# A change to a kernel

A Trainium2 kernel in Tile. Each change is traced through the code before it is run; then its result is given, and at the end why.

## The inputs

From the reference program:

~~~python
D_MODEL = 1024
BATCH = 1
SEQ = 256
DEPTH = 2
CTX_LEN = 256
GRID_W = 64
EPS = 1e-6
ROPE_BASE = 10000.0
BLOCK = 128
A_HEADS = 4
A_QK = 32
A_V = 2 * A_QK
A_W = A_HEADS * A_V
B_HEADS = 6
B_KV = 2
B_HD = 64
WINDOW = 128
B_W = B_HEADS * B_HD
C_HEADS = 4
C_DK = 48
C_DV = 96
C_GATE_RANK = 16
C_GATE_NORM = 16.0
C_CHUNK = 64
C_W = C_HEADS * C_DV
MIX_W = A_W + B_W + C_W
A_QK_W = A_HEADS * 2 * A_QK
B_KV_W = B_KV * B_HD
C_QK_W = C_HEADS * C_DK
IN_SIZES = (A_QK_W, A_QK_W, A_W, B_W, B_KV_W, B_KV_W, C_QK_W, C_QK_W, C_W, C_W, 2 * C_GATE_RANK)
IN_W = 2 * A_QK_W + A_W + B_W + 2 * B_KV_W + 2 * C_QK_W + 2 * C_W + 2 * C_GATE_RANK
D_FF = 2816
N_EXPERTS = 8
TOP_K = 2
D_FF_EXPERT = 3584
kernel_name = 'hybrid_diffattn_swa_gla_moe_prefix_trunk'
_drawn_inputs = setup_inputs
def setup_inputs(seed: int = 0) -> dict:
    key = jax.random.key(seed)
    ks = jax.random.split(key, 26)
    f32 = jnp.float32
    n_dense = (DEPTH + 1) // 2
    n_moe = DEPTH // 2
    def nrm(k, shape, fan_in, gain=1.0):
        return jax.random.normal(k, shape, f32) * (gain * fan_in ** -0.5)
    def gain(k, shape):
        return 1.0 + 0.05 * jax.random.normal(k, shape, f32)
    return {
        'x': jax.random.normal(ks[0], (BATCH, SEQ, D_MODEL), f32),
        'c': jax.random.normal(ks[1], (BATCH, D_MODEL), f32),
        'ctx': jax.random.normal(ks[2], (BATCH, CTX_LEN, D_MODEL), f32),
        'c_ctx': jax.random.normal(ks[3], (D_MODEL,), f32),
        'norm1_g': gain(ks[4], (DEPTH, D_MODEL)),
        'norm2_g': gain(ks[5], (DEPTH, D_MODEL)),
        'ada_w': nrm(ks[6], (DEPTH, D_MODEL, 6 * D_MODEL), D_MODEL, 0.5),
        'ada_b': 0.02 * jax.random.normal(ks[7], (DEPTH, 6 * D_MODEL), f32),
        'w_in': nrm(ks[8], (DEPTH, D_MODEL, IN_W), D_MODEL),
        'w_out': nrm(ks[9], (DEPTH, MIX_W, D_MODEL), MIX_W),
        'a_lambda': 0.1 * jax.random.normal(ks[10], (DEPTH, 4, A_QK), f32),
        'a_norm_g': gain(ks[11], (DEPTH, A_V)),
        'b_sink': jax.random.normal(ks[12], (DEPTH, B_HEADS), f32),
        'c_gate_w2': nrm(ks[13], (DEPTH, 2, C_GATE_RANK, C_HEADS * C_DK), C_GATE_RANK),
        'c_gate_b': 1.0 + 0.1 * jax.random.normal(ks[14], (DEPTH, 2, C_HEADS * C_DK), f32),
        'c_norm_g': gain(ks[15], (DEPTH, C_DV)),
        'ffn_w_gate': nrm(ks[16], (n_dense, D_MODEL, D_FF), D_MODEL),
        'ffn_w_up': nrm(ks[17], (n_dense, D_MODEL, D_FF), D_MODEL),
        'ffn_w_down': nrm(ks[18], (n_dense, D_FF, D_MODEL), D_FF),
        'moe_router': nrm(ks[19], (n_moe, D_MODEL, N_EXPERTS), D_MODEL),
        'moe_w_gate': nrm(ks[20], (n_moe, N_EXPERTS, D_MODEL, D_FF_EXPERT), D_MODEL),
        'moe_w_up': nrm(ks[21], (n_moe, N_EXPERTS, D_MODEL, D_FF_EXPERT), D_MODEL),
        'moe_w_down': nrm(ks[22], (n_moe, N_EXPERTS, D_FF_EXPERT, D_MODEL), D_FF_EXPERT),
        'final_g': gain(ks[23], (D_MODEL,)),
    }
def setup_inputs(seed=0):
    import zlib
    import numpy as np
    out = dict(_drawn_inputs(seed))
    spreads = {}
    factors = {'a_lambda': 4.475, 'a_norm_g': 4.74, 'b_sink': 8.0, 'c_gate_b': 5.132, 'c_norm_g': 5.649}
    for name, (base, spread) in spreads.items():
        noise = np.random.default_rng([zlib.crc32(name.encode()), seed]).standard_normal(out[name].shape)
        drawn = base * np.exp(spread * noise) if base else spread * noise
        out[name] = jnp.asarray(drawn.astype(out[name].dtype))
    for name, factor in factors.items():
        out[name] = (out[name] * factor).astype(out[name].dtype)
    return out
~~~

## The kernel

This version passes the check below. Parts that the changes do not touch are left out, as marked.

~~~python
import itertools
import math
from contextlib import ExitStack
import numpy as np
import concourse.bass as bass
import concourse.tile as tile
from concourse import mybir
from concourse._compat import with_exitstack
F32 = mybir.dt.float32
F32R = mybir.dt.float32r
BF = mybir.dt.bfloat16
I32 = mybir.dt.int32
U32 = mybir.dt.uint32
AF = mybir.ActivationFunctionType
OP = mybir.AluOpType
AX = mybir.AxisListType
PSUM = bass.MemoryType.PSUM
# ... lines 18 to 26 left out
def _const_arrays():
# ... lines 28 to 35 left out
    row = np.repeat(np.arange(4, dtype=f), 64)
    col = np.tile(np.arange(64, dtype=f), 4)
    for nm, dim in (("A", 32), ("B", 64)):
# ... lines 39 to 63 left out
    c["mask"] = np.stack([s <= t, s >= t], 1).reshape(128, 256).astype(f)
# ... lines 65 to 73 left out
    return cols, np.ascontiguousarray(np.concatenate([v.astype(f) for v in c.values()], 1))
CCOL, CARR = _const_arrays()
LEAD = 2
class Plan:
    LATENCY = {"PE": 0.2, "DMA": 1.5, "none": 0.0}
# ... lines 79 to 82 left out
    def add(self, engine, us, f, after=(), rank=0.0, take=(), give=(), order=()):
        after = [a for a in after if a is not None] + [self.last[n] for n in order if n in self.last]
        self.ops.append((engine, us, f, after, rank, take, give))
        for n in order:
            self.last[n] = len(self.ops) - 1
        return len(self.ops) - 1
    def release(self, after, rings):
        return self.add("none", 0.0, lambda: None, after, 0.0, (), rings)
    def lag(self, a, engine):
        e = self.ops[a][0]
        return self.LATENCY.get(e, 0.13) if e != engine or e == "DVE" else 0.0
    def run(self):
# ... lines 95 to 102 left out
        while ready:
            best = None
            for i, t in ready.items():
                engine, us, f, after, rank, take, give = self.ops[i]
                if engine != "none":
                    t = max(t, clock.get(engine, 0.0))
# ... lines 109 to 137 left out
        return max(ends.values())
# ... lines 139 to 143 left out
def trunk(ctx: ExitStack, tc: tile.TileContext, A, out, dbg=None):
# ... lines 145 to 147 left out
    small = ctx.enter_context(tc.tile_pool(name="small", bufs=4))
# ... lines 149 to 153 left out
    pc = phase.enter_context(tc.tile_pool(name="pconst", bufs=1))
    k2 = phase.enter_context(tc.tile_pool(name="k2", bufs=1))
    def P2(nm="big"):
        return ps.tile([128, 2, 512], F32, name=nm, tag="big", bufs=2)
    def P1(shape=(128, 512), nm="sm"):
        return ps.tile(list(shape), F32, name=nm, tag="sm", bufs=4)
# ... lines 160 to 163 left out
    def acc4(n=4, kind=None):
        if kind == "single":
            return [P1(nm="acc") for _ in range(n)]
        b = P2("acc2")
        a = [b[:, 0, :], b[:, 1, :]]
        if n > 2:
# ... lines 170 to 172 left out
            else:
                a += [P1(nm="acc") for _ in range(n - 2)]
        return a
    act = nc.scalar.activation
    tt = nc.vector.tensor_tensor
    ts = nc.vector.tensor_scalar
    stt = nc.vector.scalar_tensor_tensor
    mm = nc.tensor.matmul
# ... lines 181 to 183 left out
        if nm in dbg:
# ... lines 185 to 188 left out
    cst2 = pc.tile([128, nmid - nearly], F32)
# ... lines 190 to 200 left out
    def rsqrt_steps(get, scale, nm):
        w = []
        def begin():
            dst, src = get()
# ... lines 205 to 217 left out
    def rsqrt(dst, src, scale, nm, between=None):
# ... lines 219 to 225 left out
    add = plan.add
    ppar = pc.tile([128, 144], F32)
# ... lines 228 to 230 left out
    sil = pc.tile([128, KD, 32], F32)
# ... lines 232 to 234 left out
    def start():
# ... lines 236 to 249 left out
        def turned(i, h):
            w[i, h] = P1(nm="xtp")
# ... lines 252 to 259 left out
        def rows(nm, n, o):
            def transposed():
                w["p" + nm] = P1(nm="ppt")
# ... lines 263 to 277 left out
        a = add("PE", 0.1, f, [const, dma], -30, ["sm"], ["work"])
# ... lines 279 to 283 left out
        sums = [add("ACT", 1.04, lambda i=i: squared(i), [x[i // 2]], -20, ["b16"] if i == 0 else ()) for i in range(4)]
        copies, turns = [], []
        for i in range(4):
            for h in range(2):
                a = add("PE", 0.6, lambda i=i, h=h: turned(i, h), [x[i // 2], const], -20, ["sm"])
# ... lines 289 to 291 left out
        a = add("PE", 0.1, f, [const, r], -20, ["sm"], ["work"])
# ... lines 293 to 295 left out
    def rsqrt_ops(get, scale, nm, after, rank, give=()):
        begin, root, newton = rsqrt_steps(get, scale, nm)
# ... lines 298 to 300 left out
    def parts(make, n, after, rank, take=(), give=(), order=()):
# ... lines 302 to 312 left out
        def __init__(self, load, us, nk, n, rank, views, pieces=None, rings=("hi", "lo"), after=(), load_rank=None):
# ... lines 314 to 331 left out
    def ada(l, b0, nb, rings, rank, after=()):
        w = {"raw": []}
        n = nb * 128
        per = KD // len(rings)
# ... lines 336 to 345 left out
        def products(i):
            if i == 0:
                w["pm"] = P1(nm="adap")
# ... lines 349 to 354 left out
        def turned():
            w["pt"] = P1((128, nb, 4, 32), nm="adat")
# ... lines 357 to 362 left out
        a = add("PE", n * 0.002, lambda: products(0), [loads[(len(rings) - 1) // 2], have_c], rank, ["sm"])
        a = add("PE", n * 0.002, lambda: products(1), [a, *have], rank)
        a = add("ACT", act_us(n), rows, [a], rank, ["work"], ["sm", *rings])
        a = add("PE", 0.11 * nb, turned, [a], rank, ["sm"], ["work"])
# ... lines 367 to 384 left out
    def squares(k, t0, t1, after, rank, place=None):
# ... lines 386 to 406 left out
    class Norm:
# ... lines 408 to 413 left out
        def bank(self, nm, cols):
            if self.shared is None:
                return P1((128, self.nt * cols), nm=nm)
            if nm not in self.shared:
                self.shared[nm] = P1((128, 4 * cols), nm=nm)
            return self.shared[nm][:, self.t0 // 128 * cols:self.t1 // 128 * cols]
        def stats(self):
# ... lines 421 to 425 left out
            for i in range(self.nt):
                c = slice(i * 128, (i + 1) * 128)
# ... lines 428 to 433 left out
            self.pr = self.bank("nrb", 128)
            for i in range(self.nt):
                mm(self.pr[:, i * 128:(i + 1) * 128], self.r[:, i:i + 1].to_broadcast([128, 128]), ident, start=True, stop=True)
        def in_halves(self, k):
            for j, half in enumerate(self.halves):
                s = 1 - half
                yield slice(half * 256, half * 256 + 256), slice(j * 256, j * 256 + 256), self.a[:, k, s:s + 1], self.sh[:, k, s:s + 1]
        def shifted(self, k, o):
            act(o, self.x[k].rearrange("p (t c) -> p t c", t=2), AF.Identity, bias=self.sh[:, k, 0:1])
        def gained(self, k):
            self.x[k] = self.work("xn")[:, :self.t1 - self.t0]
            for o, i, gain, _ in self.in_halves(k):
                stt(self.x[k][:, i], xT[:, k, o], gain, self.pr[:, i], op0=OP.mult, op1=OP.mult)
        def high(self, k, hi):
            for o, i, _, shift in self.in_halves(k):
                act(hi[:, k, o], self.x[k][:, i], AF.Identity, bias=shift)
        def low(self, k, hi, lo):
            for o, i, _, shift in self.in_halves(k):
                stt(lo[:, k, o], self.x[k][:, i], shift, hi[:, k, o], op0=OP.add, op1=OP.subtract)
    def norm_mod(l, sec_sc, g, sec_sh, after, rank, lead=None):
        a = consts.tile([128, KD, 2], F32, name=f"a{sec_sc}_{l}")
        t, tiles, shared = {}, {}, {}
        gains = {}
        def gain(k):
            stt(a[:, k:k + 2], mods[l][:, sec_sc * 8 + k:sec_sc * 8 + k + 2, :], 1.0, g[:, k:k + 2, None].to_broadcast([128, 2, 2]),
                op0=OP.add, op1=OP.mult)
        for k in range(0, KD, 2):
            gains[k] = gains[k + 1] = add("DVE", 0.08, lambda k=k: gain(k), [mod[l, sec_sc * 8 + k], mod[l, sec_sc * 8 + k + 1]], rank)
        def places():
            for x in ("hi", "lo"):
                t[x] = k16.tile([128, KD, 512], F32R, name="h" + x, tag="b16", bufs=2)
        one = len(after) == 1
        last = None
        for half, before in enumerate(after):
            n = Norm(a, l, sec_sh, (0, 1) if one else (half,), lambda nm: K2(nm=nm), shared)
            c = n.t1 - n.t0
            if "rows" in sumsq:
                n.stats()
                b = None
            else:
                b = add("PE", 0.75, n.stats, before, rank, ["sm"] if half == 0 else (), ["work"] * (1 + half))
            b = rsqrt_ops(n.for_root, 1.0 / D, "nr", [b] + list(before), rank, ["sm"] if half == 1 else ())
            b = add("PE", c * 0.0017, n.spread, [b], rank, ["sm"] if half == 0 else ())
            if half == 0:
                first = add("none", 0.0, places, [b], rank, ["b16", "b16"])
            scaled = []
            for k in range(KD):
                r = (rank + half / 10 if lead is None or half or k > LEAD else lead) + k / 100
                x = add("DVE", len(n.halves) * 0.4, lambda n=n, k=k: n.gained(k), [b, gains[k]], r, ["work"])
                scaled.append(x)
                x = add("ACT", len(n.halves) * 0.4, lambda n=n, k=k: n.high(k, t["hi"]), [x, first, mod[l, sec_sh * 8 + k]], r)
                tiles[half, k] = add("DVE", len(n.halves) * 0.4, lambda n=n, k=k: n.low(k, t["hi"], t["lo"]), [x], r, (),
                                     ["work"])
        plan.release(scaled, ["sm"])
        return t, tiles
    def wsplit(raw, shape):
        n = shape[1] * shape[2]
        hi = ring.tile([128, 2048], F32R, name="whi", tag="hi", bufs=2)[:, :n].rearrange("p (k f) -> p k f", k=shape[1])
        lo = ring.tile([128, 2048], F32R, name="wlo", tag="lo", bufs=2)[:, :n].rearrange("p (k f) -> p k f", k=shape[1])
        split(hi, lo, raw)
        return hi, lo
    def w_cols(src, segs, hk):
        cols = sum(n for _, n in segs)
        raw = wraw(4, cols)
        o = 0
        for s0, n in segs:
            nc.sync.dma_start(out=raw[:, :, o:o + n], in_=src[hk * 512:(hk + 1) * 512, s0:s0 + n]
                              .rearrange("(k p) f -> p k f", p=128))
            o += n
        return raw
    def mm3(o, lh, ll, rh, rl, start, stop):
        mm(o, lh, rh, start=start, stop=False)
        mm(o, lh, rl, start=False, stop=False)
        mm(o, ll, rh, start=False, stop=stop)
    def gated(l, kk, p, halves):
        for half in halves:
            s = slice(half * 256, half * 256 + 256)
            stt(xT[:, kk, s], p[:, s], mods[l][:, 16 + kk, 1 - half:2 - half], xT[:, kk, s], op0=OP.mult, op1=OP.add)
    wm = K2((128, 256), nm="wm")
    identb = pc.tile([128, 128], BF)
# ... lines 514 to 519 stand in the diff
        att_bufs.append(a_t)
    pdma = nc.gpsimd.dma_start
    def bcast(src, ap):
        return bass.AP(tensor=src.tensor, offset=src.offset, ap=[[0, 128]] + ap)
    def layer_params_load(l, d):
        lp = K2((128, 4, 32), nm="lp")
        pdma(out=lp, in_=bcast(A["a_lambda"][l], [[32, 4], [1, 32]]))
        ng = pc.tile([128, 1], F32, name=f"ang{l}")
        for h in range(2):
            pdma(out=ng[h * 64:(h + 1) * 64, :], in_=A["a_norm_g"][l].rearrange("(p o) -> p o", o=1))
        skr = small.tile([128, 2, 3], F32, name="skr", bufs=1)
        pdma(out=skr, in_=bcast(A["b_sink"][l], [[3, 2], [1, 3]]))
        gb = pc.tile([128, 384], F32, name="gb", tag="gb")
        nc.sync.dma_start(out=gb, in_=bcast(A["c_gate_b"][l], [[1, 384]]))
        cn = pc.tile([128, 4, 96], F32, name="cng", tag="cng")
        nc.sync.dma_start(out=cn, in_=bcast(A["c_norm_g"][l], [[0, 4], [1, 96]]))
        w2 = pc.tile([128, 384], F32, name="w2pad", tag="w2pad")
        nc.gpsimd.memset(w2, 0.0)
        pdma(out=w2[48:64, 0:192], in_=A["c_gate_w2"][l, 0])
        pdma(out=w2[112:128, 192:384], in_=A["c_gate_w2"][l, 1])
        d.update(ang=ng, gb=gb, cng=cn, w2=w2)
        return {"lp": lp, "skr": skr}
    def layer_params(l, d, raw):
        pr = K2((128, 2, 32), nm="lpp")
        tt(pr, raw["lp"][:, 0:4:2, :], raw["lp"][:, 1:4:2, :], op=OP.mult)
        sm = small.tile([128, 2], F32, name="lps", bufs=1)
        nc.vector.tensor_reduce(sm, pr, axis=AX.X, op=OP.add)
        act(sm, sm, AF.Exp)
        nl = pc.tile([128, 1], F32, name=f"neglam{l}")
        stt(nl, sm[:, 1:2], LAM_INIT[l], sm[:, 0:1], op0=OP.subtract, op1=OP.subtract)
        ts(d["ang"], d["ang"], 1.0 - LAM_INIT[l], None, op0=OP.mult)
        sk = pc.tile([128, 3, 2], F32, name=f"sink{l}")
        nc.vector.tensor_copy(sk.rearrange("p t j -> p j t"), raw["skr"])
        nsk = pc.tile([128, 3, 2], F32, name=f"nsink{l}")
        ts(nsk, sk, -1.0, None, op0=OP.mult)
        d.update(neglam=nl, sink=sk, nsink=nsk)
    def new_hl():
        wh = ring.tile([128, 2048], F32R, name="whi", tag="hi", bufs=2)
        wl = ring.tile([128, 2048], F32R, name="wlo", tag="lo", bufs=2)
        return wh, wl
    def accumulators(kinds):
        a = {}
        def at(j):
            if j not in a:
                if kinds[j] == "sm":
                    a[j] = P1(nm="acc")
                else:
                    b = P2("acc2")
                    a[j], a[j + 1] = b[:, 0, :], b[:, 1, :]
            return a[j]
        take, give, mate, first = [], [], [], False
        for j, x in enumerate(kinds):
            first = x == "big" and not first
            take.append([x] if x == "sm" or first else [])
            give.append([x] if x == "sm" or not first or j + 1 == len(kinds) else [])
            mate.append(j if x == "sm" else min(j + 1, len(kinds) - 1) if first else j - 1)
        return at, take, give, mate
    def group(weights, n_out, one, us, rank, take, korder=False, needs=lambda j, kk: ()):
        last, base = {}, 0
        for w in weights:
            todo = [(j, k) for j in range(n_out) for k in range(len(w.ready))]
            if korder:
                todo.sort(key=lambda v: v[1])
            for i, (j, k) in enumerate(todo):
                new, end = j not in last, i == len(todo) - 1
                after = [w.ready[k], *needs(j, base + k)]
                if not new:
                    after.append(last[j])
                elif not take[j]:
                    after.append(last[j - 1])
                if end:
                    after += list(last.values())
                last[j] = add("PE", us(j), lambda j=j, kk=base + k, w=w, k=k: one(j, kk, w, k), after, rank,
                              take[j] if new else (), w.rings if end else (), ["big"] if new and "big" in take[j] else ())
            base += len(w.ready)
        return last
    def group_halves(weights, starts, one, ranks, take, tiles):
        last = {}
        rows = [(w, k) for w in weights for k in range(len(w.ready))]
        for half in range(2):
            for kk, (w, k) in enumerate(rows):
                todo = [j for j, t0 in enumerate(starts) if t0 < half * 256 + 256]
                for j in todo:
# ... lines 603 to 608 left out
                    if end:
                        after += list(last.values())
                    last[j] = add("PE", 0.33, lambda j=j, kk=kk, w=w, k=k, half=half: one(j, kk, w, k, slice(half * 256, half * 256 + 256)),
# ... lines 612 to 614 left out
    def weights_C(l, hk, rank, load_rank=None):
# ... lines 616 to 631 left out
    def weights_down(c, g, k0, kn, rank, own=False):
# ... lines 633 to 642 left out
    def mixing(l, base, t, tiles, wC, started=None):
# ... lines 644 to 647 left out
        T, done = {}, {}
# ... lines 649 to 651 left out
        def finish(outs, at, ends, give, mate, rank):
            a = None
            for j, (nm, i, off, t0) in enumerate(outs):
                def copy(j=j, nm=nm, i=i, t0=t0):
                    T[nm, i] = KT(nm=nm + str(i))
                    copy_act(T[nm, i][:, t0:], at(j)[:, t0:])
                a = done[nm, i] = add("ACT", act_us(TOK - t0), copy, [ends[j], ends[mate[j]], a], rank, ["long"], give[j])
        def dmajor(ws, outs, rank, korder=False):
# ... lines 660 to 667 left out
            return list(ends.values())
        def tmajor(ws, nm, ts_, fin, rank):
            at, take, give, mate = accumulators(["big"] * len(ts_))
            def one(j, kk, w, k):
                p, s = at(j)[:, :384], slice(ts_[j] * 128, ts_[j] * 128 + 128)
# ... lines 673 to 679 left out
            return list(ends.values())
        def copied(nm, i, p, after, give, rank):
            def copy():
                T[nm, i] = KT((128, 384), nm=nm + str(i))
                copy_act(T[nm, i], p())
            done[nm, i] = add("ACT", act_us(384), copy, after, rank, ["long"], give)
            return done[nm, i]
        def silu_r(nm, i, p, after, give, rank):
            w = {}
            def begin():
                T[nm, i] = KT((128, 384), nm=nm + str(i))
# ... lines 691 to 695 left out
            a = add("DVE", 0.48, lambda: tt(T[nm, i], p(), w["e"], op=OP.mult), [a], rank, (), ["work", *give])
            done[nm, i] = add("DVE", 0.48, lambda: tt(T[nm, i], T[nm, i], d["cng"].rearrange("p h f -> p (h f)"), op=OP.mult),
# ... lines 698 to 703 left out
        a = add("Pool", 6.5, params_load, [params_free.get(l - 1), None if started else wC[1].loaded], base + 60, ["work"])
# ... lines 705 to 707 left out
        mask = C("mask").rearrange("p (d t) -> p d t", d=2).bitcast(U32)
        mix, S = {}, {}
        G = {}
        uses = {i: [] for i in range(4)}
        state = {}
        turn = {}
        def prepC(i, rank, after=()):
            s = slice(i * 128, (i + 1) * 128)
            need = i in qts
            w = {}
            def gates():
                w["p"] = P1(nm="gp")[:, :384]
                mm(w["p"], T["qC", 0][:, s], d["w2"], start=True, stop=True)
# ... lines 721 to 729 left out
            def logs():
                for dr in range(2):
                    v = [t_[:, 192 * dr:192 * dr + 192].rearrange("p (h f) -> p h f", h=4) for t_ in (w["x"], w["ab"])]
                    stt(w["lg"][:, dr, :, :48], v[0], 0.0, v[1], op0=OP.min, op1=OP.subtract)
            def to_end():
                w["pe"] = P1(nm="peC")[:, :384].rearrange("p (d f) -> p d f", d=2)
                for dr in range(2):
                    mm(w["pe"][:, dr, :].rearrange("p (h f) -> p h f", h=4), mend[:, dr, :], w["lg"][:, dr, :, :48],
                       start=True, stop=True)
            def ends_():
                G["ke", i] = K2((128, 2, 192), nm="ekC")
                act(G["ke", i], w["pe"], AF.Exp)
            def keys_():
                w["pk"] = P1((128, 4, 64), nm="pkC")
                for pr in range(2):
                    nc.tensor.transpose(w["pk"][:, 2 * pr:2 * pr + 2, :].rearrange("p a b -> p (a b)"), T["kC", pr][:, s], ident)
            def weighted():
                for dr in range(2):
                    v = G["ke", i][:, dr].rearrange("p (h f) -> p h f", h=4)
                    tt(v, w["pk"][:, :, :48], v, op=OP.mult)
            a = add("PE", 0.66, gates, [done["qC", 0], done["params"], *after], rank, ["sm"])
# ... lines 751 to 757 left out
            e = add("PE", 0.66, to_end, [a], rank, ["sm"])
            b = add("ACT", 0.38, ends_, [e], rank, ["work"], ["sm"])
            k = add("PE", 0.22, keys_, [done["kC", 0], done["kC", 1], e], rank, ["sm"])
            done["ke", i] = add("DVE", 0.55, weighted, [b, k], rank, (), ["sm"])
            used = [k]
            for pr in range(2):
                def decays(pr=pr):
                    w["pb", pr] = P1(nm="pbC")[:, :260].rearrange("p (d t) -> p d t", d=2)
                    for dr in range(2):
                        mm(w["pb", pr][:, dr, :], w["lg"][:, dr, 2 * pr:2 * pr + 2, :].rearrange("p h f -> p (h f)"),
                           mcum[:, dr, :], start=True, stop=True)
                def queries_(pr=pr):
                    w["qk", pr] = K2((128, 4, 128), nm="qkC")
                    G["qd", i, pr], G["ki", i, pr] = w["qk", pr][:, 0:2], w["qk", pr][:, 2:4]
                    act(G["qd", i, pr], w["pb", pr][:, :, :128], AF.Exp)
                def decay(pr=pr):
                    G["dec", i, pr] = small.tile([128, 2, 2], F32, name="dcC", bufs=8)
                    act(G["dec", i, pr], w["pb", pr][:, :, 128:130], AF.Exp)
                def scaled_q(pr=pr):
                    qd = G["qd", i, pr]
                    stt(qd, qd, DK ** -0.5, T["qC", pr][:, None, s].to_broadcast([128, 2, 128]), op0=OP.mult, op1=OP.mult)
                def scaled_k(pr=pr):
                    ki = G["ki", i, pr]
                    tt(ki, ki, T["kC", pr][:, None, s].to_broadcast([128, 2, 128]), op=OP.mult)
                a = add("PE", 0.45, decays, [logs_, e], rank + pr * 0.1, ["sm"], ["work"] if pr == 1 else ())
                b = []
                if need:
                    x = add("ACT", 0.28, queries_, [a], rank + pr * 0.1, ["work"])
                    used.append(add("DVE", 0.36, scaled_q, [x, done["qC", pr]], rank + pr * 0.1))
                    y = add("ACT", 0.28, lambda pr=pr: act(G["ki", i, pr], w["pb", pr][:, :, :128], AF.Exp, scale=-1.0), [x],
                            rank + pr * 0.1)
                    used.append(add("DVE", 0.36, scaled_k, [y, done["kC", pr]], rank + pr * 0.1))
                    done["qk", i, pr] = used[-2:]
                    b = [y]
                done["dec", i, pr] = add("ACT", 0.06, decay, [a, *b], rank + pr * 0.1, (), ["sm"])
            done["prep", i] = used
            return logs_
        def step(dr, i, rank, first=False, update=True):
            own = not first and i in qts
            if own and ("Sp", i) not in done:
                def place():
                    G["Sp", i] = k2.tile([128, 2, 2, 2, 96], F32, name="spC", tag="sp", bufs=2)
                    nc.gpsimd.memset(G["Sp", i], 0.0)
                done["Sp", i] = add("Pool", 0.7, place, [state.get((dr, 0))], rank, ["sp"])
            for pr in range(2):
                w = {}
                def entry(pr=pr):
                    for hh in range(2):
                        r = slice(64 * hh, 64 * hh + 48)
                        ts(G["Sp", i][r, pr, dr, hh, :], G["S"][r, pr, dr, :], G["dec", i, pr][r, dr, 1:2], None, op0=OP.mult)
                def outer(pr=pr, w=w):
                    w["pu"] = P1((128, 96), nm="puC")
                    for hh in range(2):
                        r, h = slice(64 * hh, 64 * hh + 48), 2 * pr + hh
                        mm(w["pu"][r, :], G["ke", i][:, dr, 48 * h:48 * h + 48], T["vC", i][:, 96 * h:96 * h + 96],
                           start=True, stop=True)
                def taken(pr=pr, w=w):
                    for hh in range(2):
                        r = slice(64 * hh, 64 * hh + 48)
                        s = G["S"][r, pr, dr, :]
                        if first:
                            nc.vector.tensor_copy(s, w["pu"][r, :])
                        else:
                            stt(s, s, G["dec", i, pr][r, dr, 0:1], w["pu"][r, :], op0=OP.mult, op1=OP.add)
                before = state.get((dr, pr))
                if own:
                    before = add("DVE", 0.37, entry, [before, done["dec", i, pr], done["Sp", i]], rank)
                    done.setdefault(("entry", i), []).append(before)
                if update:
                    a = add("PE", 0.17, outer, [done["ke", i], done["vC", i], turn.get((dr, pr))], rank, ["sm"])
                    turn[dr, pr] = a
                    uses[i].append(a)
                    state[dr, pr] = add("DVE", 0.46, taken, [a, before, done["dec", i, pr], done["S"]], rank, (), ["sm"])
        def outC(i, have, rank):
            w = {}
            prev = None
            for pr in range(2):
                def inter(pr=pr):
                    if pr == 0:
                        w["po"] = P1(nm="poC")[:, :384]
                    for n, dr in enumerate(have):
                        mm(w["po"][:, 192 * pr:192 * pr + 192], G["qd", i, pr][:, dr, :],
# ... lines 840 to 860 stand in the diff
                copy_act(w["t"], w["po"].rearrange("p (h f) -> p h f", h=4))
            def squared():
                w["sq"] = K2((128, 4, 96), nm="sqC")
                act(w["sq"], w["po"].rearrange("p (h f) -> p h f", h=4), AF.Square)
            def summed():
                w["ss"] = small.tile([128, 4], F32, name="ssC", bufs=2)
                nc.vector.tensor_reduce(w["ss"], w["sq"], axis=AX.X, op=OP.add)
            def for_root():
                w["r"] = small.tile([128, 4], F32, name="rsC", bufs=2)
                return w["r"], w["ss"]
            def turned():
                w["tp"] = P1((128, 3, 128), nm="tpC")
                tf = w["t"].rearrange("p h f -> p (h f)")
                for j in range(3):
                    nc.tensor.transpose(w["tp"][:, j, :], tf[:, j * 128:(j + 1) * 128], ident)
            c = add("ACT", 0.4, copied_, [prev], rank, ["work"])
            a = add("ACT", 0.4, squared, [c], rank, ["work"], ["sm"])
            a = add("DVE", 0.5, summed, [a], rank, (), ["work"])
            a = rsqrt_ops(for_root, 1.0 / 96, "rsC", [a], rank)
            a = add("DVE", 0.48, lambda: tt(w["t"], w["t"], w["r"][:, :, None].to_broadcast([128, 4, 96]), op=OP.mult), [a, c], rank)
            a = add("DVE", 0.48, lambda: tt(w["t"], w["t"], T["rC", i].rearrange("p (h f) -> p h f", h=4), op=OP.mult),
                    [a, done["rC", i]], rank)
            a = add("PE", 0.34, turned, [a], rank, ["sm"], ["work"])
            ci = slice(i * 128, (i + 1) * 128)
            done["oC", i] = parts(lambda: [(mix["C", 0][:, :, ci], mix["C", 1][:, :, ci], w["tp"])], 384, [a, done["mixC"]], rank,
                                  (), ["sm"])[1]
            return a
        def groupC(rank):
            def places():
                for j in range(2):
                    mix["C", j] = k2.tile([128, 3, 512], F32R, name="mixC", tag="mixC", bufs=2)
                G["S"] = k2.tile([128, 2, 2, 96], F32, name="stC", tag="stC", bufs=1)
            done["mixC"] = done["S"] = add("none", 0.0, places, [done["qC", 0]], rank, ["mixC", "mixC"])
            x = prepC(1, rank)
            step(1, 1, rank + 1, first=True)
            x = prepC(0, rank + 2, [x])
            step(1, 0, rank + 3)
            step(0, 0, rank + 4, first=True)
            o = [x]
            if not last:
                o.append(outC(0, (1,), rank + 5))
            step(0, 1, rank + 6)
            if not last:
                o.append(outC(1, (0,), rank + 7))
            x = prepC(3, rank + 8, o[-1:])
            step(1, 3, rank + 9)
            x = prepC(2, rank + 10, [x])
            step(0, 2, rank + 11)
            step(1, 2, rank + 12, update=False)
            outC(2, (0, 1), rank + 13)
            step(0, 3, rank + 14, update=False)
            outC(3, (0, 1), rank + 15)
            for i in range(4):
                plan.release(uses[i], ["work"])
            plan.release([a for i in range(4) for a in done["prep", i]] + [done["prep", 2][0]], ["long"] * 4)
            out = [done["oC", i] for i in qts]
            plan.release(out + [a for i in range(4) for a in uses[i]], ["long"] * (4 + len(qts)))
            return out
        def rope(nm, i, pn, rank):
            w = {}
            def swapped():
                w["p"] = P1((128, 256), nm="rp")
                mm(w["p"], C("perm" + pn), T[nm, i][:, 256:], start=True, stop=True)
            def sines():
                w["t"] = K2((128, 2, 256), nm="rt")
                tt(w["t"][:, 0], w["p"], C("sin" + pn), op=OP.mult)
            a = add("PE", 0.44, swapped, [done[nm, i]], rank, ["sm"])
            a = add("DVE", 0.36, sines, [a], rank, ["work"], ["sm"])
            a = add("DVE", 0.36, lambda: tt(w["t"][:, 1], T[nm, i][:, 256:], C("cos" + pn), op=OP.mult), [a], rank)
            done[nm, i] = add("DVE", 0.36, lambda: tt(T[nm, i][:, 256:], w["t"][:, 0], w["t"][:, 1], op=OP.add), [a], rank, (),
                              ["work"])
        sc = 32 ** -0.5
        r0A = pc.tile([128, 2, 4, 2, 2], F32, name="r0A", tag="r0A")
        keys = {}
        queries = {}
        def high_low(o, src_, q0_, n, after, rank, give=()):
            return parts(lambda: [(*[v[:, q0_:] for v in o()], src_()[:, q0_:])], n, after, rank, ["long", "work"], give)[1]
        def new_keys(nm):
            def places():
                keys[nm] = KT(dt=F32R, nm="thi"), K2(dt=F32R, nm="tlo")
                return keys[nm]
            return places
        def maskA(tq, rank):
# ... lines 944 to 946 left out
            k = high_low(new_keys(("A", tq)), lambda: T["kA", tq], 0, TOK, [done["kA", tq]], rank, ["long"])
            z = add("Pool", 3.5, zero, [done["qA", tq]], rank, ["b16"])
            for g in range(4):
                r = slice(g * 32, g * 32 + 32)
                m = parts(lambda r=r, g=g: [(queries["A", tq][r, 0, g, q0:], queries["A", tq][r, 1, g, q0:], T["qA", tq][r, q0:])],
                          L, [z, done["qA", tq]], rank + g / 8)[1]
                done["mA", tq, g] = [k, m]
        def maskB(tqs, rank):
# ... lines 955 to 961 left out
            for i, tq in enumerate(tqs):
                for g in range(2):
                    r = slice(g * 64, g * 64 + 64)
                    m = parts(lambda r=r, g=g, tq=tq: [(queries["B", tq][r, 0, g, q0:], queries["B", tq][r, 1, g, q0:],
                                                        T["qB", tq][r, q0:])], L, [z, done["qB", tq]], rank + i)[1]
# ... lines 967 to 969 left out
        def scores(o, b, g, qs, k, nk, more=False):
# ... lines 971 to 975 left out
                u["sm"] = small.tile([128, 2], F32, name="smx", bufs=6)
# ... lines 977 to 986 left out
        def transposed(u, j):
            u["pT", j] = p = P1(nm="pT")
# ... lines 989 to 992 left out
        def unit(qt, i, S, S_us, after, rank, highest_, scale, final):
            nk = 256 if qt < 2 else 512
            x = nk / 512
            u = {"nk": nk, "i": i, "qs": slice(qt * 128, (qt + 1) * 128)}
            a = add("PE", S_us * x, lambda: S(u), after, rank, ["big", "units"], ["b16"] if final else (), ["S", "big"])
# ... lines 998 to 1000 left out
            a = add("ACT", 0.24 + 0.42 * x, lambda: exps(u, 0, scale), [b, pairs.get(i // 2)], rank,
# ... lines 1002 to 1007 left out
        def unitA(tq, qt, hh, first, i, rank):
            r = r0A[:, tq, qt, hh, :]
            def S(u):
                u["S"] = P2("sA")
                for m in range(2):
                    scores(u["S"][:, m, :u["nk"]], queries["A", tq], 2 * hh + m, u["qs"], keys["A", tq], u["nk"])
# ... lines 1014 to 1021 left out
            def values():
                u["po"] = po = P1((128, 128), nm="oAp")
                eT = [first["e"][1], u["e"][1]]
                for j in range(u["nk"] // 128):
                    for h in range(2):
                        mm(po[64 * h:64 * h + 64, :], T["vAB", j][:, (2 * tq + h) * 64:(2 * tq + h) * 64 + 64],
                           eT[h][:, j * 128:(j + 1) * 128], start=j == 0, stop=j == u["nk"] // 128 - 1)
            u, x = unit(qt, i, S, 1.3, [j for g in (2 * hh, 2 * hh + 1) for j in done["mA", tq, g]], rank, scaled_max, sc,
                        (qt, hh) == (3, 1))
# ... lines 1031 to 1033 left out
            a = add("PE", 0.44 * x, lambda: transposed(u, 0), [a], rank, ["sm"])
            u["K"] = add("ACT", 0.06 + 0.42 * x, lambda: back(u, 0, 1), [a], rank, (), ["sm"])
            if hh == 1:
                a = add("PE", 1.04 * x, values, [first["K"], u["K"], *[done["vAB", j] for j in range(4)]], rank, ["sm"],
                        ["units", "units", ("hi", "lo")[i // 2 % 2]])
                done["oA", tq, qt] = add("ACT", 0.16, lambda: copy_act(T["qA", tq][:, u["qs"]], u["po"]), [a], rank, (), ["sm"])
            return u
        def unitB(tq, qt, i, rank):
# ... lines 1042 to 1056 left out
            def values():
                u["po"] = po = P1((128, 128), nm="oBp")
                for k in range(u["nk"] // 128):
                    for j in range(2):
                        mm(po[64 * j:64 * j + 64, :], T["vAB", k][:, 256 + 64 * j:320 + 64 * j],
# ... lines 1062 to 1073 left out
            for j in range(2):
                a = add("DVE", 0.12 + 0.28 * x, lambda j=j: scaled(j), [c], rank + j)
                a = add("PE", 0.44 * x, lambda j=j: transposed(u, j), [a], rank + j, ["sm"])
                K.append(add("ACT", 0.06 + 0.42 * x, lambda j=j: back(u, j, j), [a], rank + j, (), ["sm"]))
            a = add("PE", 1.04 * x, values, K, rank, ["sm"], ["units", ("hi", "lo")[i // 2 % 2]] if i % 2 else ["units"])
            done["oB", tq, qt] = parts(lambda: [(mix["B", tq][0][:, u["qs"]], mix["B", tq][1][:, u["qs"]], u["po"])], 128, [a], rank,
                                       (), ["sm"])[1]
            return u
        def finA(tq, rank):
# ... lines 1083 to 1085 left out
            def squares_():
                w["sq"] = K2(nm="sqA")
                act(w["sq"][:, q0:], T["qA", tq][:, q0:], AF.Square)
            def stats():
                w["st"] = P1((128, n, 2), nm="stA")
# ... lines 1091 to 1099 left out
            def spread():
                w["pr"] = P1(nm="rbA")
# ... lines 1102 to 1105 left out
            def scale():
                o = T["qA", tq]
# ... lines 1108 to 1112 left out
            a = add("PE", 0.19 * n, stats, [a], rank, ["sm"], ["work"])
# ... lines 1114 to 1116 left out
            a = add("PE", 0.23 * n, spread, [a], rank, ["sm"])
            a = add("DVE", 0.1 + 0.0014 * L, scale, [a], rank, (), ["sm"])
            done["mixA", tq] = high_low(places, lambda: T["qA", tq], q0, L, [a], rank, ["long"])
        def out_C(m, rank, have):
# ... lines 1121 to 1127 left out
            def products(k):
                if k == 0:
                    outs["a", m] = P1(nm="oCp")
# ... lines 1131 to 1136 left out
            for k in range(3):
                a = add("PE", 0.0013 * L, lambda k=k: products(k), [a, *b], rank, ["sm"] if k == 0 else (),
# ... lines 1139 to 1162 left out
        read += tmajor(weights(src, [(1792, 384)], R + 150), "vC", range(4), copied, R + 150)
# ... lines 1164 to 1182 left out
        done["keysB"] = high_low(new_keys("B"), lambda: T["kB", 0], 0, TOK, [done["kB", 0]], R + 10 * (nA - 5), ["long"])
# ... lines 1184 to 1204 left out
    def out_proj(l, base, mix, done, end, squares_place=None):
# ... lines 1206 to 1221 left out
        def pieces_A(w, i):
            c, k = divmod(i, 2)
            cs = slice(c * 512, c * 512 + 512)
# ... lines 1225 to 1231 left out
        sums = [[], []]
        read = []
        for c in range(2):
            R = base + 5200 + 100 * c
            halves = [slice(q0, TOK)] if last or c == 0 else [slice(0, 256), slice(256, TOK)]
            for h, s in enumerate(halves):
# ... lines 1238 to 1244 left out
                for m, g in order:
# ... lines 1246 to 1255 left out
                    pe = ends[m] = add("PE", 0.0013 * (s.stop - s.start) * (2 + g), product, after, R + h * 50, tk,
                                       (wB[c].rings if g else wA.rings if c else ()) if free else (), ["big"] if "big" in tk else ())
                read += list(ends.values())
# ... lines 1259 to 1282 left out
    def ffn(base, t, tiles, first_rank):
        def chunk_product(w, m, hk, at):
            ms = slice(m * 128, m * 128 + 128)
# ... lines 1286 to 1290 left out
        sums = [[], []]
        silu = None
        for g in range(2):
            f0 = g * 1408
            H = []
            ready = []
            for ci, (c0, cn) in enumerate(((0, 512), (512, 512), (1024, 384))):
# ... lines 1298 to 1300 left out
                for i, w_ in enumerate((wg, wu)):
# ... lines 1302 to 1316 left out
                    else:
                        ws = weights(w_, [(f0 + c0, cn)], R + 10 * i)
                        at, take, give, mate = accumulators((["sm"] * 4 if (g, ci, i) == (0, 0, 1) else ["big", "big", "sm", "sm"])[:n])
                        ends, prev = {}, None
                        for hk in range(2):
                            for m in range(n):
                                new, end = hk == 0, m == n - 1
                                after = [*ws[hk].ready, prev if new and not take[m] else None, ends.get(m)]
                                after += [tiles[h, 4 * hk + k] for h in range(2) for k in range(4)]
                                if end:
                                    after += list(ends.values())
                                prev = ends[m] = add("PE", 2.6, lambda w=ws[hk], m=m, hk=hk, at=at: chunk_product(w, m, hk, at),
                                                     after, R + 10 * i, take[m] if new else (), ws[hk].rings if end else (),
                                                     ["big"] if new and "big" in take[m] else ())
                    read += list(ends.values())
                    gu.append((at, give, ends))
                (at_g, give_g, ends_g), (at_u, give_u, ends_u) = gu
                prev = [None, None]
                for m in range(n):
# ... lines 1336 to 1342 left out
                    a = silu = prev[0] = add("ACT", 0.52, gate, [ends_g[m], prev[0]], R + 12, ["work"], give_g[m])
                    a = prev[1] = add("DVE", 0.62, lambda m=m, w=w, at=at_u: tt(w["sg"], w["sg"], at(m), op=OP.mult),
                                      [a, ends_u[m], prev[1]], R + 12, (), give_u[m])
# ... lines 1346 to 1354 left out
            for c in range(2):
# ... lines 1356 to 1360 left out
                for h, s in enumerate([slice(0, 256), slice(256, TOK)] if final else [slice(0, TOK)]):
                    at, take, give, mate = accumulators(["sm"] * 2 if final else ["big", "big", "sm", "sm"])
                    prev, ends, pe = {}, {}, None
# ... lines 1364 to 1366 left out
                    for i, m in order:
                        def product(i=i, m=m, w=ws[i], at=at, s=s, final=final, H=H, k0=k0s[i]):
                            p = at(m // 2)[:, m % 2 * 256:m % 2 * 256 + 256] if final else at(m)
                            ms = slice(m * 128, m * 128 + 128)
                            for k in range(len(w.ready)):
                                hh, hl = H[k0 + k]["h"]
                                mm3(p, w.w[0][:, k, ms], w.w[1][:, k, ms], hh[:, s], hl[:, s], i + k == 0,
                                    i == 2 and k == len(w.ready) - 1)
                        kn = len(ws[i].ready)
                        after = [*ws[i].ready, *ready[k0s[i]:k0s[i] + kn], ends.get(m)]
# ... lines 1377 to 1380 left out
                        pe = ends[m] = prev[i, m] = add("PE", 0.0013 * (s.stop - s.start) * kn, product, after, R + h * 50,
                                                   tk if new else (), ws[i].rings if finish else (),
                                                   ["big"] if new and "big" in tk else ())
                    used += list(ends.values())
                    before = None
                    for m in range(4):
                        kk = c * 4 + m
                        def onto(m=m, kk=kk, at=at, final=final, h=h):
                            for x in ((h,) if final else range(2)):
                                v = slice(x * 256, x * 256 + 256)
# ... lines 1391 to 1406 left out
    before = [have_x[0]]
    wC = []
    for k in range(0, KD, 2):
        before = ada(0, k, 2, ["long"] * 4, k - 10, before)
        before = ada(0, 8 + k, 2, ["long"] * 4, k - 9, before)
        if k % 4 == 0:
            wC.append(weights_C(0, k // 4, 0.005 + k / 100, k - 9))
    t, tiles = norm_mod(0, 1, g1g[0], 0, [have_x], 0)
    mix, done, end = mixing(0, 0, t, tiles, wC)
    sums = out_proj(0, 0, mix, done, end)
    t, tiles = norm_mod(0, 4, g2g[0], 3, sums, 52, 49)
    sums = ffn(6000, t, tiles, 52.005)
    t, tiles = norm_mod(1, 1, g1g[1], 0, sums, 7505, 7502)
    wC = [weights_C(1, hk, 7505.005 + 0.04 * hk, 8100) for hk in range(2)]
    outs = [("qC", 0, 0, 0), ("kC", 0, 256, 0), ("kC", 1, 384, 0), ("qC", 1, 128, 256)]
    at, take, give, mate = accumulators(["big"] * 4)
# ... lines 1423 to 1427 left out
    mix, done, end = mixing(1, 10000, t, tiles, None, (outs, at, ends, give, mate))
# ... lines 1429 to 1436 left out
    RANKS = ((slice(0, 1), 0), (slice(2, 4), 1), (slice(5, 7), 3), (slice(1, 8, 3), 5))
# ... lines 1438 to 1511 left out
    def prepare(i, hi=(0, 2), lo=(0, 2), n=2):
# ... lines 1513 to 1517 left out
        for j in range(n):
            for k in range(c * j, c * j + c, 1 if isinstance(raw, list) else c):
                v = slice(k, k + (1 if isinstance(raw, list) else c))
# ... lines 1521 to 1560 left out
    def final_turned():
        final["p"] = P1(nm="ppt")
        nc.tensor.transpose(final["p"][:, :KD], final["r"], ident[:KD, :KD])
    x = add("DMA", 0.45, final_load, [have_x[0]], 10300, ["work"])
    x = add("PE", 0.1, final_turned, [x], 10300, ["sm"], ["work"])
# ... lines 1566 to 1590 left out
    def part_tile(nm, dt=F32):
        if nm in fixed:
# ... lines 1593 to 1620 left out
    plT = P1((NE, 256), nm="lgp")
# ... lines 1622 to 1628 left out
    pl = P1((128, 2, NE), nm="lgt")
# ... lines 1630 to 1640 left out
    rank = mo.tile([128, 2, NE], F32, name="rank")
# ... lines 1642 to 1645 left out
    tt(cmp_, oth, own, op=OP.is_gt)
    tt(tie, oth, own, op=OP.is_ge)
    nc.vector.copy_predicated(cmp_, elow, tie)
    nc.vector.tensor_reduce(rank, cmp_, axis=AX.X, op=OP.add)
    selb = mo.tile([128, 2, NE], F32, name="selb")
    ts(selb, rank, 2.0, None, op0=OP.is_lt)
    ppos = P1((128, 2, NE), nm="ppos")
# ... lines 1653 to 1665 left out
    def gathering(oh, n):
# ... lines 1667 to 1670 left out
        def piece(k, i, src, copy):
            p = P1((128, 2, 256), nm="gth")[:, :, :n]
# ... lines 1673 to 1726 left out
    by_place = {nm: mo.tile([128, 2, NE], F32, name=nm + "S") for nm in ("pos", "comb")}
    o = {}
    def counted():
        pcnt = P1((128, NE), nm="pcnt")
# ... lines 1731 to 1741 left out
    def ties():
        nc.vector.copy_predicated(o["c"], C("elow").bitcast(U32).rearrange("p (a b) -> p a b", a=NE), o["t"])
# ... lines 1744 to 1781 left out
    def g2_row(h):
        if h == 0:
            rows["g2row"] = [KT(nm="g2row") for _ in range(2)]
        p = P1(nm="rowp")
# ... lines 1786 to 1798 left out
    def hidden(gs, in_pairs):
# ... lines 1800 to 1810 left out
        def parts_(q):
            pt = P1(nm="mtp")
# ... lines 1813 to 1821 left out
    def hidden_folded(gs, in_pairs):
# ... lines 1823 to 1835 left out
        def parts_(q):
            p = P1((128, 2, 4, 64), nm="mtp")
# ... lines 1838 to 1859 left out
    def scattering(oh, weight, py):
        u = {}
        def turned():
            u["o"] = mo.tile([128, 256], F32R, name="ohT", tag="ohT", bufs=1)
            p = P1((128, 256), nm="ohp")
# ... lines 1865 to 1878 left out
        def back(h, t):
            p = P1(nm="sct")
# ... lines 1881 to 1883 left out
        def last():
            u["y", 1] = part_tile("my")
            pieces = [slice(256 * c, 256 * c + 256) for c in range(2)]
            for c in pieces:
                tt(u["y", 1][:, c], py[1][:, c], rows["g2row"][1][:, c], op=OP.mult)
            p = [[P1(nm="sct") for t in range(2)] for h in range(2)]
# ... lines 1890 to 1903 left out
        before = last and last()
# ... lines 1905 to 1947 left out
    per = len(slots) // NE
# ... lines 1949 to 1952 left out
    gus, py, hid, within = {}, {}, {}, {}
    silus, products = {}, {}
    for i, (kind, n, h) in enumerate(slots):
# ... lines 1956 to 1961 left out
        if kind == "down" and h == 0 and c == 0:
            py[e] = [P1(nm=f"py{j}") for j in range(2)]
# ... lines 1964 to 1989 left out
        if kind == "up" and ends:
# ... lines 1991 to 1994 left out
            else:
# ... lines 1996 to 1998 left out
                later[i + 1] = gather[6:] + later.get(i + 1, [])
# ... lines 2000 to 2019 left out
    with tc.If(largest > 0):
        for nm, n, dt in (("xh", 4, F32R), ("xl", 4, F32R), ("hid", 2, F32R), ("gated", 2, F32R), ("oh", 1, F32R),
                          ("my", 1, F32), ("fy", 3, F32)):
# ... lines 2023 to 2026 left out
        with tc.For_i(0, NE, 1) as e:
# ... lines 2028 to 2042 left out
            py = [P1(nm=f"py{h}") for h in range(2)]
# ... lines 2044 to 2082 left out
~~~

## The check

Each version is built for the chip and then run in the instruction-level simulator with its race detector on. The run must end, and the outputs must be finite and agree with the reference within bounds. A version can fail by a data race, a semaphore race, a deadlock, NaN or inf, wrong values, a read of memory that it has not written, or a refusal by the build. The simulator fills memory that was never written with NaN and refuses most reads of bytes that still belong to an earlier tile. Tile gives a tile its slot at its first write; tiles of one tag take their slots in the order in which the code first writes them, while other ready work may be reordered; a deadlock over slots is found when the kernel is built.

## Change 1, to the kernel above

~~~diff
--- before.py
+++ after.py
@@ -514,6 +514,7 @@
     wmaskb = pc.tile([128, 2, 128], BF)
     bonesT = C("bones")
     att_bufs = []
+    att_sums = [pc.tile([128, 128], F32, name=f"atts{i}") for i in range(2)]
     for i in range(2):
         a_t = pc.tile([128, 2, 128], F32, name=f"att{i}")
         nc.gpsimd.memset(a_t, 0.0)
@@ -840,21 +841,22 @@
                            G["Sp", i][:, pr, dr].rearrange("p h f -> p (h f)"), start=n == 0, stop=False)
                 x = add("PE", 0.17 * len(have), inter, [prev, *done["qk", i, pr], *done["entry", i]], rank, ["sm"] if pr == 0 else ())
                 prev = x
+                def products_(pr=pr):
+                    w["pa"] = P1((128, 2, 2, 128), nm="paC")
+                    for dr in range(2):
+                        for hh in range(2):
+                            r = slice(64 * hh, 64 * hh + 48)
+                            mm(w["pa"][:, hh, dr, :], G["ki", i, pr][r, dr, :], G["qd", i, pr][r, dr, :], start=True, stop=True)
+                both = add("PE", 0.5, products_, [x, *done["qk", i, pr]], rank, ["sm"])
                 for hh in range(2):
                     h = 2 * pr + hh
-                    def products_(pr=pr, hh=hh, h=h):
-                        r = slice(64 * hh, 64 * hh + 48)
-                        w["pa", h] = P1((128, 2, 128), nm="paC")
-                        for dr in range(2):
-                            mm(w["pa", h][:, dr, :], G["ki", i, pr][r, dr, :], G["qd", i, pr][r, dr, :], start=True, stop=True)
+                    def masked(hh=hh):
+                        nc.vector.copy_predicated(att_bufs[hh], mask, w["pa"][:, hh])
+                        tt(att_sums[hh], att_bufs[hh][:, 0, :], att_bufs[hh][:, 1, :], op=OP.add)
                     def values(hh=hh, h=h):
-                        for dr in range(2):
-                            mm(w["po"][:, 96 * h:96 * h + 96], att_bufs[hh][:, dr, :], T["vC", i][:, 96 * h:96 * h + 96],
-                               start=False, stop=hh == 1 and dr == 1)
-                    a = add("PE", 0.44, products_, [x, *done["qk", i, pr]], rank, ["sm"])
-                    a = add("DVE", 0.36, lambda hh=hh, h=h: nc.vector.copy_predicated(att_bufs[hh], mask, w["pa", h]),
-                            [a, turn.get(hh)], rank, (), ["sm"])
-                    prev = turn[hh] = add("PE", 0.4, values, [a, prev, done["vC", i]], rank, (),
+                        mm(w["po"][:, 96 * h:96 * h + 96], att_sums[hh], T["vC", i][:, 96 * h:96 * h + 96], start=False, stop=hh == 1)
+                    a = add("DVE", 0.58, masked, [both, turn.get(hh), turn.get(1 - hh) if hh else None], rank, (), ["sm"] * hh)
+                    prev = turn[hh] = add("PE", 0.2, values, [a, prev, done["vC", i]], rank, (),
                                           ["work"] + (["sp"] if pr == 1 else []) if hh == 1 else ())
             def copied_():
                 w["t"] = K2((128, 4, 96), nm="oC")
~~~

### Trace

1. The diff, hunk by hunk.
- Hunk 1: adds `att_sums`, two fp32 SBUF tiles `atts0`, `atts1` of [128, 128] in `pc`, with no memset.
- Hunk 2a: `products_` moves out of the `hh` loop. One PSUM tile `w["pa"] = P1((128, 2, 2, 128), nm="paC")` of tag `sm` replaces two tiles of (128, 2, 128). Four matmuls run in the order `dr` outer, `hh` inner, planned as the single op `both`.
- Hunk 2b: `masked` does `copy_predicated` from `w["pa"][:, hh]` into `att_bufs[hh]`, then a DVE add of the two directions into `att_sums[hh]`.
- Hunk 2c: `values` becomes one matmul per head with `att_sums[hh]` as stationary operand, `stop=hh == 1`.
- Hunk 2d: `masked` waits on `both`, `turn.get(hh)` and, for `hh` = 1, `turn.get(0)`; it gives back `["sm"] * hh`.

2. Does the new PSUM tile fit its tag? The free size is 2 × 2 × 128 = 512 fp32 = 2048 bytes, exactly one bank, equal to the default `P1` shape (128, 512). The four outputs lie at `[:, hh, dr, :]`: bytes 0–511 (hh 0, dr 0), 512–1023 (0, 1), 1024–1535 (1, 0), 1536–2047 (1, 1). All four cover partitions 0–127 of one bank. Each output is 128 columns, inside the limit. The tag does not grow.

3. Do the four `start=True` matmuls damage each other through the written-bits? Each has `start=True, stop=True`, so each clears the bank's bits and overwrites its own columns. The Trainium skill, page "PSUM — Partial Sum Buffer", states that such a clear touches bits and not data. Nothing accumulates into `paC`, so all four blocks keep their values. `w["po"]` is a separate live tile in its own bank, and its bits are untouched by these clears.

4. Which row tiles write that bank? The operands are `G["ki", i, pr][r, dr, :]` and `G["qd", i, pr][r, dr, :]` with `r = slice(64 * hh, 64 * hh + 48)`. The loop by hand, for any `pr`:
- dr 0, hh 0: operand partitions 0–47, output bytes 0–511.
- dr 0, hh 1: operand partitions 64–111, output bytes 1024–1535.
- dr 1, hh 0: partitions 0–47, bytes 512–1023.
- dr 1, hh 1: partitions 64–111, bytes 1536–2047.

The Trainium skill, page "TensorE: Matmul & The Clock Gate", states that the row position of a matmul comes from the partition where its operands start, and that matmuls in distinct row groups run concurrently, starting a few nanoseconds apart. The contraction is 48 rows, so the sequence is row tile 0, 64, 0, 64, back to back on TensorE.

5. Does anything separate these writes? The inputs `ki` and `qd` are complete before the first of the four, the tile has its slot from the first write, and the four output ranges are disjoint, so no data dependency lies between them. Tile gives two TensorE instructions on one bank queue order only. Matmuls start and finish in program order, but that leaves their streams overlapping in time when the row groups differ. The same PSUM page states that different row tiles may not access one bank at the same time, that software must synchronize them, and that two such writes into one bank and quadrant raise the collision error at four or more fp32 columns per matmul. Here each matmul writes 128 columns over all four quadrants. The removed block held the separation: `w["pa", h] = P1((128, 2, 128), nm="paC")` gave each head its own tile, and two live tiles never share a bank, so each bank saw one row tile only. That separation goes with the block. The finding: the first two matmuls of `products_` are an unordered pair of writes from row tiles 0 and 64 into one PSUM bank. It arises in the first call, `outC(0, (1,), rank + 5)` of layer 0 with `pr` = 0, and at every later `products_`.

6. Is `att_sums[hh]` written before it is read? `tt(att_sums[hh], att_bufs[hh][:, 0, :], att_bufs[hh][:, 1, :], op=OP.add)` writes all 128 × 128 elements, and `values` is planned after `a`, the op that holds this add. Both inputs start at partition 0 in SBUF, a legal DVE pair. The bytes of `att_bufs` outside the mask come from `nc.gpsimd.memset(a_t, 0.0)`; the mask is constant, so they stay zero on every trip. No unwritten byte is read.

7. Is the rewrite of `att_sums[hh]` ordered against the earlier head's matmul? For h = 2, `masked(0)` lists `turn.get(0)`, the `values` op of h = 0, so it is traced after that read, and Tile adds the write-after-read wait on the tile. For h = 3 `turn.get(1)` does the same for h = 1. Across calls `turn` persists within `mixing`, which covers the next token tile.

8. Does `w["pa"]` name the right tile when `masked` runs? The key is shared by both `pr`. `products_` for `pr` = 1 follows `x`, the `inter` of `pr` = 1, which lists `prev`, the `values` of h = 1, which follows `masked(1)`, which follows `turn.get(0)` and so `masked(0)`. Both readers are traced before the name is rebound.

9. Do the `sm` tokens balance? Before: two takes and two gives per `pr`. After: `both` takes one; `["sm"] * 0` gives none and `["sm"] * 1` gives one, at `masked(1)`, the last reader by step 8. At most two of the four slots are held by one `outC` (`poC` and `paC`), fewer than before. No slot cycle arises from these lines. The body of `Plan.run` is left out.

10. Are the values the same? The old code added att[0]ᵀ·v and att[1]ᵀ·v into `po`; the new code adds (att[0] + att[1])ᵀ·v with the same `T["vC", i][:, 96 * h:96 * h + 96]`. The two agree up to fp32 rounding. `inter` opens columns 192·pr to 192·pr + 191 with `start=n == 0`, and `values` adds with `start=False`. The `pr` = 1 start comes after both heads of `pr` = 0 have finished, by the `prev` chain. `mask` is (128, 2, 128) and matches `w["pa"][:, hh]`. All `values` matmuls contract over 128 partitions, one row tile.

11. Space: 2 × 512 = 1024 bytes more per partition in `pc`. The total cannot be formed, since most pools are left out.

12. Weighing. Bits, names, tokens, first writes and arithmetic all close on printed lines. The one fault that stays is step 5: consecutive matmuls from row tiles 0 and 64 into the single bank of `paC`, with queue order alone between them. It is present on every schedule and is met at the first `products_`. Wrong sums would only follow from it. A lack of SBUF space is a remote possibility that the printed lines do not show. The forecast is a failure by PSUM bank conflict.

Verdict before the run: it fails with a data race (chance of passing: 14 in 100).

### Result

The version failed with a data race.

~~~text
PsumBankConflict: PSUM bank conflict (core 0): PE WRITE(paC_972) and the earlier PE WRITE(paC_972) both use PSUM bank 3, partitions 0-31, and nothing orders them: the earlier instruction is PE instruction #390 and engine PE is only synchronized with PE instructions through #369. PSUM collision: two Tensor Engine matmuls from different row tiles (stationary operands at SBUF partitions 0 and 64, tiling mode 64x128) write the same PSUM bank quadrant (partitions 0-127 and 0-127) without ordering. The PE array runs different row tiles of one tiling mode concurrently; on trn2 this is NRT error 1004 (PSUM_COLLISION) at 4 or more fp32 columns per matmul and silently wrong sums at 1-2 columns.
Prior Instruction I-973 :  PE Matmult wait:S[DVE_49]>=141 out=[dt.float32@paC_972_set:[[512, 128], [1, 128]]] in=[dt.float32@qkC_912_set:[[512, 48], [1, 128]], dt.float32@qkC_912_set+256:[[512, 48], [1, 128]]] start_tensor_calc=True stop_tensor_calc=True tile_size=(64, 128) tile_position=(0, 0) 
Current Instruction I-974 :  PE Matmult out=[dt.float32@paC_972_set+256:[[512, 128], [1, 128]]] in=[dt.float32@qkC_912_set+32768:[[512, 48], [1, 128]], dt.float32@qkC_912_set+33024:[[512, 48], [1, 128]]] start_tensor_calc=True stop_tensor_calc=True tile_size=(64, 128) tile_position=(64, 0) 
~~~

## Trying a fix

Step 5 found this fault. `PE WRITE(paC_972)` appears twice in bank 3: I-973 is `dr` 0, `hh` 0 (row tile 0), and I-974, 256 elements further on, is `dr` 0, `hh` 1 (row tile 64). A repair must give each `hh` its own PSUM tile.

~~~diff
--- before.py
+++ after.py
@@ -842,19 +842,19 @@
                 x = add("PE", 0.17 * len(have), inter, [prev, *done["qk", i, pr], *done["entry", i]], rank, ["sm"] if pr == 0 else ())
                 prev = x
-                def products_(pr=pr):
-                    w["pa"] = P1((128, 2, 2, 128), nm="paC")
-                    for dr in range(2):
-                        for hh in range(2):
-                            r = slice(64 * hh, 64 * hh + 48)
-                            mm(w["pa"][:, hh, dr, :], G["ki", i, pr][r, dr, :], G["qd", i, pr][r, dr, :], start=True, stop=True)
-                both = add("PE", 0.5, products_, [x, *done["qk", i, pr]], rank, ["sm"])
+                both = x
                 for hh in range(2):
                     h = 2 * pr + hh
-                    def masked(hh=hh):
-                        nc.vector.copy_predicated(att_bufs[hh], mask, w["pa"][:, hh])
+                    def products_(pr=pr, hh=hh, h=h):
+                        r = slice(64 * hh, 64 * hh + 48)
+                        w["pa", h] = P1((128, 2, 128), nm="paC")
+                        for dr in range(2):
+                            mm(w["pa", h][:, dr, :], G["ki", i, pr][r, dr, :], G["qd", i, pr][r, dr, :], start=True, stop=True)
+                    both = add("PE", 0.25, products_, [both, *done["qk", i, pr]], rank, ["sm"])
+                    def masked(hh=hh, h=h):
+                        nc.vector.copy_predicated(att_bufs[hh], mask, w["pa", h])
                         tt(att_sums[hh], att_bufs[hh][:, 0, :], att_bufs[hh][:, 1, :], op=OP.add)
                     def values(hh=hh, h=h):
                         mm(w["po"][:, 96 * h:96 * h + 96], att_sums[hh], T["vC", i][:, 96 * h:96 * h + 96], start=False, stop=hh == 1)
-                    a = add("DVE", 0.58, masked, [both, turn.get(hh), turn.get(1 - hh) if hh else None], rank, (), ["sm"] * hh)
+                    a = add("DVE", 0.58, masked, [both, turn.get(hh), turn.get(1 - hh) if hh else None], rank, (), ["sm"])
                     prev = turn[hh] = add("PE", 0.2, values, [a, prev, done["vC", i]], rank, (),
                                           ["work"] + (["sp"] if pr == 1 else []) if hh == 1 else ())
~~~

Each bank of `paC` now receives one row tile only, and two live tiles never share a bank. Each product takes one `sm` token and its `masked` returns it, so one `outC` holds at most three of four. The second product follows the first, so `masked(0)` is never starved by it. The summed attention and the single `values` matmul stay. The altered plan order and the unseen space total of `pc` remain as risks, both small against the fault closed. Chance of passing: 85 in 100.

The patched version passed the check.

The run confirms that the conflict is gone and that the `sm` plan still builds; the patched version was not run on a chip. The patch cures the fault by giving each head its own `paC` tile. It gives up the single `both` op and its one `sm` token per `pr`. The planned edge from the first product to the second was not tested alone, so the run does not show that it is needed. The "must" of the try is too strong: a tile for each head is one repair, and a wait between the matmuls of different row tiles would also keep their writes apart.

## Why change 1 failed

The deciding rule comes from the Trainium skill, page "PSUM — Partial Sum Buffer": different row tiles must not write one bank at the same time, and software has to keep them apart. A chip would be harmed too: that page reports the collision error, status 1004, from four fp32 columns per matmul, and these write 128.

The trace in hindsight. Steps 4 and 5 decided it, and the message bears them out.

The doubt of step 11 is settled: the version built, so the extra 1024 bytes per partition fit. Step 9 and the token count of the try rested on the left-out body of `Plan.run`. Neither build reported a slot deadlock, although the patched version takes two `sm` tokens per `pr` again.

The patched version keeps `att_sums`, the add and the single `values` matmul, and its pass supports steps 6, 7 and 10 in the simulator. Step 8 concerned the shared key `w["pa"]`, which the patched version replaces with `w["pa", h]`; no run carried the shared key to the end. No second fault was named.

To carry over. When a change merges several matmul outputs into one PSUM bank, list the start partition of each matmul's operands. If they differ, as 0 and 64 do here, the matmuls are of one tiling mode, as both are 64x128 here, and no wait or explicit drain separates them, they are row tiles that can write one bank at once, and they can collide where their outputs share a quadrant of that bank, even on disjoint columns.
